# A change to a kernel

A Trainium2 kernel in Tile. Each change is traced through the code before it is run; then its result is given, and at the end why.

## The inputs

From the reference program:

~~~python
D_MODEL = 1024
BATCH = 1
SEQ = 512
DEPTH = 2
GRID_W = 64
CTX_LEN = 256
EPS = 1e-6
N_MIXERS = 3
POOL_SLOT, ATTN_SLOT, SGU_SLOT = 0, 1, 2
N_POOL_LAYERS = len(range(POOL_SLOT, DEPTH, N_MIXERS))
N_ATTN_LAYERS = len(range(ATTN_SLOT, DEPTH, N_MIXERS))
N_SGU_LAYERS = len(range(SGU_SLOT, DEPTH, N_MIXERS))
CTX_LAST_READER = max([i for i in range(DEPTH) if i % N_MIXERS == ATTN_SLOT], default=-1)
POOL_WINDOWS = (2, 4, 8, 16)
POOL_GROUPS = len(POOL_WINDOWS)
POOL_CH = D_MODEL // POOL_GROUPS
HEAD_DIM = 64
N_Q_HEADS = D_MODEL // HEAD_DIM
N_KV_HEADS = 4
Q_PER_KV = N_Q_HEADS // N_KV_HEADS
Q_DIM = N_Q_HEADS * HEAD_DIM
KV_DIM = N_KV_HEADS * HEAD_DIM
QKV_DIM = Q_DIM + 2 * KV_DIM
ROPE_THETA = 10000.0
ROPE_AXIS_DIM = HEAD_DIM // 2
Q_BLOCK = 128
CHUNK = 128
SGU_WIDTH = D_MODEL
SGU_CH = 128
SGU_GROUPS = SGU_WIDTH // SGU_CH
N_EXPERT_GROUPS = 4
EXPERTS_PER_GROUP = 4
N_EXPERTS = N_EXPERT_GROUPS * EXPERTS_PER_GROUP
TOPK_IN_GROUP = 2
D_EXPERT = 256
def setup_inputs(seed=0):
    out = dict(first_inputs(seed))
    for name, value in second_inputs(seed + 1).items():
        if name != "x":
            out[name + "_2"] = value
    return out
def setup_inputs(seed=0):
    import zlib
    import numpy as np
    out = dict(_drawn_inputs(seed))
    spreads = {}
    factors = {'norm1_g': 4.539,
     'pool_ls': 3.415,
     'attn_qg': 8.0,
     'attn_kg': 8.0,
     'moe_brg': 20.754,
     'moe_bre': 37.401,
     'norm2_g': 6.733,
     'pool_b': 3.188,
     'ffn_conv_b_2': 20.933,
     'norm_gains_2': 4.614}
    for name, (base, spread) in spreads.items():
        noise = np.random.default_rng([zlib.crc32(name.encode()), seed]).standard_normal(out[name].shape)
        drawn = base * np.exp(spread * noise) if base else spread * noise
        out[name] = __import__('jax').numpy.asarray(drawn.astype(out[name].dtype))
    for name, factor in factors.items():
        out[name] = (out[name] * factor).astype(out[name].dtype)
    return out
~~~

## The kernel

This version passes the check below. Parts that the changes do not touch are left out, as marked.

~~~python
import math
import numpy as np
import concourse.bass as bass
import concourse.mybir as mybir
from concourse.masks import make_identity
F32 = mybir.dt.float32
F32R = mybir.dt.float32r
F16 = mybir.dt.float16
BF16 = mybir.dt.bfloat16
I32 = mybir.dt.int32
AF = mybir.ActivationFunctionType
ALU = mybir.AluOpType
AX = mybir.AxisListType
ds = bass.ds
D = 1024
NCH = 8
T = 512
TC = 256
EPS = 1e-6
NEG = -1e30
NEXP = 16
# ... lines 22 to 36 left out
def build(tc, A, out, stop=None, dbg=None):
    nc = tc.nc
    V, S, G, PE = nc.vector, nc.scalar, nc.gpsimd, nc.tensor
    import contextlib
    es = contextlib.ExitStack()
    const = es.enter_context(tc.tile_pool(name="const", bufs=1))
# ... lines 43 to 46 left out
    t2p = es.enter_context(tc.tile_pool(name="t2", bufs=10))
    s8p = es.enter_context(tc.tile_pool(name="s8", bufs=10))
    smp = es.enter_context(tc.tile_pool(name="sm", bufs=1))
    psp = es.enter_context(tc.tile_pool(name="ps", bufs=8, space=bass.MemoryType.PSUM))
    drp = es.enter_context(tc.tile_pool(name="dr", bufs=1, space=bass.MemoryType.DRAM))
    ph = K()
    class phase:
        def __init__(self, **n):
            self.n = n
# ... lines 56 to 67 left out
    def PS(dt=F32):
        return psp.tile([128, 512], dt, tag="ps", name=nm("ps"))
# ... lines 70 to 78 left out
    def t2(dt=F32, n=512):
        return t2p.tile([128, 516], dt, tag="t2", name=nm("t2"))[:, 0:n]
    def s8r():
        return s8(F32R)
    def tv(shape, dt=F32):
        n = math.prod(shape)
        t = t2p.tile([128, 516 if dt == F32 else 1032], dt, tag="t2", name=nm("tv"))[:, 0:n]
        ax = "abcd"[: len(shape)]
        return t.rearrange(f"p ({' '.join(ax)}) -> p {' '.join(ax)}", **dict(zip(ax, shape)))
    def t2r():
        return t2p.tile([128, 516], F32R, tag="t2", name=nm("t2r"))[:, 0:512]
# ... lines 90 to 95 left out
    mm = PE.matmul
# ... lines 97 to 100 left out
    zero1 = const.tile([128, 1], F32, name="zero1")
    V.memset(zero1, 0.0)
    ones = const.tile([128, 1], F32, name="ones")
    V.memset(ones, 1.0)
    ones128 = const.tile([128, 128], F32, name="ones128")
    V.memset(ones128, 1.0)
    def vc(name, i=0, n=1):
        o = _VEC[name] + i
        return vec[:, o : o + n]
    def dump(name, ap):
        if dbg is not None and name in dbg:
            nc.sync.dma_start(dbg[name], ap)
    x = pers.tile([128, NCH, T], F32, name="x")
    xc = pers.tile([128, NCH, TC], F32, name="xc")
    for h in range(2):
        nc.sync.dma_start(x[:, 4 * h : 4 * h + 4, :], A["xT"][:, 4 * h : 4 * h + 4, :])
    def transpose(dst, src, idt=None):
        PE.transpose(dst, src, ident if idt is None else idt)
    epst = const.tile([128, 1], F32, name="epst")
    V.memset(epst, EPS)
    def rstd_from(ss, scale, shape, tag, o=None):
        wide_ = shape[1] > 32
        def tmp(sfx):
            return t2(n=shape[1]) if wide_ else sm(shape, tag=tag + sfx)
        r = tmp("_r")
        S.activation(r, ss, AF.Sqrt, scale=scale, bias=epst)
        y = tmp("_y")
        V.reciprocal(y, r)
        q = tmp("_q")
        V.scalar_tensor_tensor(q, y, -0.5, y, op0=ALU.mult, op1=ALU.mult)
        V.tensor_scalar(r, ss, scale, EPS, op0=ALU.mult, op1=ALU.add)
        V.tensor_tensor(q, q, r, op=ALU.mult)
        if o is None:
# ... lines 134 to 166 stand in the diff
        lo = lop.tile([128, 1024], F32R, tag="lo", name=nm("lo"))
        S.copy(hi[:, :n], raw)
        eng = G if nsplit[0] % 4 == 3 else V
        nsplit[0] += 1
        eng.tensor_tensor(lo[:, :n], raw, hi[:, :n], op=ALU.subtract)
        return hi, lo
    nraw = [0]
    ring = []
    def load_raw(src, n=2048):
        slots = [rawp] * 3
        if getattr(ph, "rawx", None) is not None:
            slots.append(ph.rawx)
        slots += ring
        pool = slots[nraw[0] % len(slots)]
        nraw[0] += 1
        raw = pool if pool in ring else pool.tile([128, 2048], F32, tag="raw", name=nm("raw"))
        d = nc.sync.dma_start(raw[:, :n], src)
        tc.keep_in_program_order(d)
        return raw
    def mm3(ps, ahi, alo, bhi, blo, start, stop):
        mm(ps, ahi, bhi, start=start, stop=False)
        mm(ps, ahi, blo, start=False, stop=False)
        mm(ps, alo, bhi, start=False, stop=stop)
    cs = const.tile([128, NCH, 32], F32, name="cs")
    V.memset(cs, 0.0)
    S.activation(cs[:, :, 0], vc("c", 0, 8), AF.Silu)
    S.activation(cs[:, :, 1], vc("c_ctx", 0, 8), AF.Silu)
    mod = [pers.tile([128, 48, 2], F32, name=f"mod{l}") for l in range(2)]
    def adaln_block(l, nb):
        adaln_mm(l, nb)
        adaln_end(l, nb)
    adps = {}
    def adaln_mm(l, nb):
        ps = adps[l, nb] = PS()
        for u in range(2):
            raw = load_raw(A["wmod"][l, nb, :, 2048 * u : 2048 * u + 2048])
            for kk in range(4):
                mm(ps[32 * kk : 32 * kk + 32, :], cs[:, 4 * u + kk, :], raw[:, 512 * kk : 512 * kk + 512],
                   start=(u == 0), stop=(u == 1), tile_position=(0, 32 * kk))
    def adaln_end(l, nb):
        ev = t2()
        S.copy(ev, adps.pop((l, nb)))
        pt = PS()
        for b in range(4):
            transpose(pt[:, b * 128 : b * 128 + 128], ev[:, b * 128 : b * 128 + 128])
        m = mod[l][:, 4 * nb : 4 * nb + 4, :]
        V.reduce_sum(m, pt.rearrange("p (b g r) -> p b r g", g=4, r=32)[:, :, 0:2, :], axis=AX.X)
        V.tensor_tensor(m, m, vc("b_mod", 48 * l + 4 * nb, 4).rearrange("p (b o) -> p b o", o=1).to_broadcast([128, 4, 2]),
                        op=ALU.add)
    def gain_mod(l, normname, chunk, r, tag):
        a = sm([128, 8], tag=tag)
        V.scalar_tensor_tensor(a, mod[l][:, 8 * chunk : 8 * chunk + 8, r], 1.0, vc(normname, 8 * l, 8),
                               op0=ALU.add, op1=ALU.mult)
        return a
    def shift(l, chunk, r):
        return mod[l][:, 8 * chunk : 8 * chunk + 8, r]
# ... lines 223 to 225 left out
    rows = [(x, T, 0), (xc, TC, 1)]
    corr = const.tile([128, 4, 16], F32, name="corr")
    S.dma_start(corr, A["corr"])
# ... lines 229 to 237 left out
    def stats(r):
        xr, n, _ = rows[r]
        ss = SumSq(n)
        for c in range(NCH):
            ss.add(xr[:, c, :])
        return ss
    def half_cols(r, h):
        a = sm([128, 4], tag=f"a1_{r}{h}")
        V.scalar_tensor_tensor(a, mod[0][:, 8 + 4 * h : 12 + 4 * h, r], 1.0, vc("norm1_g", 4 * h, 4),
                               op0=ALU.add, op1=ALU.mult)
        return a
    def half_gate(r, h):
        g_ = sm([128, 4], tag=f"gl{r}{h}")
        V.tensor_tensor(g_, mod[0][:, 16 + 4 * h : 20 + 4 * h, r], vc("pool_ls", 4 * h, 4), op=ALU.mult)
        b_ = sm([128, 4], tag=f"glb{r}{h}")
        V.tensor_tensor(b_, g_, vc("pool_b", 4 * h, 4), op=ALU.mult)
        return g_, b_
    rb, a1, gl, pooled = {}, {}, {}, {}
    ssq = [SumSq(T), SumSq(TC)]
    hps = {}
    def pool_pre(r, g):
        xr, n, _ = rows[r]
        hps[r, g] = []
        for k in range(2):
            c = 2 * g + k
            hp = wide()
            V.memset(hp[:, 0:8], 0.0)
            V.memset(hp[:, 8 + n : 16 + n], 0.0)
            tmp = t2()
            V.scalar_tensor_tensor(tmp[:, :n], xr[:, c, :], a1[r, c // 4][:, c % 4 : c % 4 + 1], rb[r][:, :n],
                                   op0=ALU.mult, op1=ALU.mult)
            S.activation(hp[:, 8 : 8 + n], tmp[:, :n], AF.Identity, bias=shift(0, 0, r)[:, c : c + 1])
            hps[r, g].append(hp)
    def pool_win(r, g):
# ... lines 272 to 277 stand in the diff
            lo_, hi_ = 0, n + 16
            for stp in range(g + 1):
# ... lines 280 to 295 stand in the diff
            ps_p.append(p)
        pooled[r, g] = ps_p
    def pool_back(r, g):
        xr, n, _ = rows[r]
        ps_p = pooled.pop((r, g))
        g_, b_ = gl[r, g // 2]
        for f in range(2):
            c = 2 * g + f
            ps = PS()
            for k in range(2):
                mm(ps[:, :n], poolw[:, (2 * g + k) * 256 + f * 128 : (2 * g + k) * 256 + f * 128 + 128],
                   ps_p[k][:, :n], start=(k == 0), stop=(k == 1))
            ev = t2()
            S.activation(ev[:, :n], ps[:, :n], AF.Identity, scale=g_[:, c % 4 : c % 4 + 1], bias=b_[:, c % 4 : c % 4 + 1])
            G.tensor_tensor(xr[:, c, :], xr[:, c, :], ev[:, :n], op=ALU.add)
    def pool_sq(r, g):
        for f in range(2):
            ssq[r].add(rows[r][0][:, 2 * g + f, :])
    rowi = const.tile([128, 128], F32, name="rowi")
    coli = const.tile([128, 1], F32, name="coli")
    rowi_i = t2p.tile([128, 516], I32, tag="t2", name="rowi_i")[:, 0:128]
    coli_i = t2p.tile([128, 516], I32, tag="t2", name="coli_i")[:, 0:1]
    G.iota(rowi_i, pattern=[[1, 128]], base=0, channel_multiplier=0)
    G.iota(coli_i, pattern=[[0, 1]], base=0, channel_multiplier=1)
    V.tensor_copy(rowi, rowi_i)
    V.tensor_copy(coli, coli_i)
    tri = const.tile([128, 128], BF16, name="tri")
    V.tensor_scalar(tri, rowi, coli, None, op0=ALU.is_gt)
    onesb = const.tile([128, 128], BF16, name="onesb")
    V.memset(onesb, 1.0)
    pri = const.tile([128, 4], F32, name="pri")
    V.tensor_scalar(pri, rowi[:, 0:4], -1.0, 4.0, op0=ALU.mult, op1=ALU.add)
# ... lines 328 to 335 left out
    def moe_start(l, segs, cap):
        st = K()
        st.l, st.cap = l, cap
        st.segs, st.ntb = [], 0
# ... lines 340 to 344 left out
        st.h2d = drp.tile([st.ntb * 128, D], F32, name=f"h2d{l}")
        st.ytok = drp.tile([2 * st.ntb * 128 + 128, D], F32, name=f"ytok{l}")
        st.LG = gsm([128, st.ntb, 20], tag="LG")
        st.wr = gsm([128, NCH, 32], tag="wr")
        S.dma_start(st.wr, A["wr"][:, l])
        st.trs = []
# ... lines 351 to 354 left out
    def moe_chunk(st, i, c):
# ... lines 356 to 362 left out
        mm(q.psl[32 * k : 32 * k + 32, : q.n], st.wr[:, c, :], hch(q, c), start=(c < 4), stop=(c >= 4),
           tile_position=(0, 32 * k))
    def moe_shift(st, i):
        q = st.segs[i]
        b2 = shift(st.l, 3, q.r)
        pc = PS()
        for c in range(NCH):
            mm(pc[:, 0:20], b2[:, c : c + 1].to_broadcast([128, 128]), st.wr[:, c, 0:20],
               start=(c == 0), stop=(c == NCH - 1))
        q.cst = gsm([128, 1, 20], tag=f"cst{i}")
        V.tensor_tensor(q.cst[:, 0, :], pc[:, 0:20], rbias[:, st.l, :], op=ALU.add)
        q.b2r = half("b2")
        for h_ in range(2):
            pt = PS()
            for c in range(4):
                transpose(pt[:, c * 128 : c * 128 + 128], b2[:, 4 * h_ + c : 4 * h_ + c + 1].to_broadcast([128, 128]))
            S.copy(q.b2r[:, 512 * h_ : 512 * h_ + 512], pt)
    def moe_close(st, i, ss):
        q = st.segs[i]
        n, nb = q.n, q.nb
        ev = t2()
        S.copy(ev[:, :n], q.psl[:, :n])
        q.rs = ss.compact(f"n2_{q.r}")
        pt = PS()
        for b in range(nb):
            transpose(pt[:, b * 128 : b * 128 + 128], ev[:, b * 128 : b * 128 + 128])
        lg = st.LG[:, q.tb0 : q.tb0 + nb, :]
        V.reduce_sum(lg, pt[:, :n].rearrange("p (b q m) -> p b m q", q=4, m=32)[:, :, 0:20, :], axis=AX.X)
        V.tensor_tensor(lg, lg, bc(q.rs.rearrange("p (b o) -> p b o", o=1), [128, nb, 20]), op=ALU.mult)
        V.tensor_tensor(lg, lg, bc(q.cst, [128, nb, 20]), op=ALU.add)
        def tr(b):
            ht = half("ht")
            for h_ in range(2):
                pt = PS()
                for c in range(4):
                    transpose(pt[:, c * 128 : c * 128 + 128], hch(q, 4 * h_ + c)[:, b * 128 : b * 128 + 128])
                S.activation(ht[:, 512 * h_ : 512 * h_ + 512], pt, AF.Copy, scale=q.rs[:, b : b + 1])
            G.tensor_tensor(ht, ht, q.b2r, op=ALU.add)
            G.dma_start(st.h2d[(q.tb0 + b) * 128 : (q.tb0 + b) * 128 + 128, :], ht)
        st.trs += [lambda b=b: tr(b) for b in range(nb)]
# ... lines 403 to 409 stand in the diff
        nblk = NEXP + nov
        N = ntb
        eb = ebase[cap]
        moe_tr(st, 2)
        gl_ = LG[:, :, 0:4]
        el_ = LG[:, :, 4:20]
        def first_max(src, tagp):
            m = gsm([128, N], tag=tagp + "m")
            V.reduce_max(m, src, axis=AX.X)
            oh = gsm([128, N, 4], tag=tagp + "o")
            V.tensor_tensor(oh, src, bc(m.rearrange("p (n o) -> p n o", o=1), [128, N, 4]), op=ALU.is_ge)
            V.tensor_tensor(oh, oh, bc(pri.rearrange("p (o j) -> p o j", o=1), [128, N, 4]), op=ALU.mult)
            m2 = gsm([128, N], tag=tagp + "p")
            V.reduce_max(m2, oh, axis=AX.X)
            V.tensor_tensor(oh, oh, bc(m2.rearrange("p (n o) -> p n o", o=1), [128, N, 4]), op=ALU.is_equal)
            return m, oh
        gm, goh = first_max(gl_, "g")
        prod = tv([N, 4, 4])
        V.tensor_tensor(prod, el_.rearrange("p n (g j) -> p n j g", j=4),
                        bc(goh.rearrange("p n (o g) -> p n o g", o=1), [128, N, 4, 4]), op=ALU.mult)
        ein = gsm([128, N, 4], tag="ein")
        V.reduce_sum(ein, prod, axis=AX.X)
        v1, oh1 = first_max(ein, "a")
        e2 = gsm([128, N, 4], tag="e2")
        V.scalar_tensor_tensor(e2, oh1, NEG, ein, op0=ALU.mult, op1=ALU.add)
        v2, oh2 = first_max(e2, "b")
        M = gsm([128, 2, N, 16], tag="M")
        for j, o_ in enumerate((oh1, oh2)):
            V.tensor_tensor(M[:, j].rearrange("p n (g i) -> p n g i", g=4),
                            bc(goh.rearrange("p n (g o) -> p n g o", o=1), [128, N, 4, 4]),
                            bc(o_.rearrange("p n (o i) -> p n o i", o=1), [128, N, 4, 4]), op=ALU.mult)
        Mb = gsm([128, N, 16], BF16, tag="Mb")
# ... lines 442 to 444 left out
        mm(psn[:, 0 : N * 16], tri, Mb.rearrange("p n e -> p (n e)"), start=True, stop=(N == 1))
        for b in range(N - 1):
            for b2_ in range(b + 1, N):
                mm(pos_ps[:, b2_, :], onesb, Mb[:, b, :], start=False, stop=(b == N - 2 and b2_ == N - 1))
        pcn = PS()
        for b in range(N):
            mm(pcn[:, 0:16], onesb, Mb[:, b, :], start=(b == 0), stop=(b == N - 1))
# ... lines 452 to 459 left out
        V.reduce_sum(nob, nobc, axis=AX.X)
        inc = gsm([128, 16], tag="inc")
        V.tensor_tensor_scan(inc, nob, zero1.to_broadcast([128, 16]), 0.0, op0=ALU.add, op1=ALU.add)
        ovb = gsm([128, 16], tag="ovb")
        V.tensor_tensor(ovb, inc, nob, op=ALU.subtract)
# ... lines 465 to 469 left out
        V.tensor_scalar(sl, pos, float(cap), None, op0=ALU.is_ge)
        V.tensor_tensor(sl, sl, bc(ovb.rearrange("p (o e) -> p o e", o=1), [128, N, 16]), op=ALU.mult)
        V.tensor_tensor(pos, pos, bc(eb[:, 0:16].rearrange("p (o e) -> p o e", o=1), [128, N, 16]), op=ALU.add)
        V.tensor_tensor(sl, sl, pos, op=ALU.add)
# ... lines 474 to 476 left out
        V.reduce_sum(slf, pm, axis=AX.X)
# ... lines 478 to 481 left out
        V.reduce_sum(blk, ge, axis=AX.X)
        lo_f = gsm([128, 2, N], tag="lo_f")
        V.scalar_tensor_tensor(lo_f, blk, -float(cap), slf, op0=ALU.mult, op1=ALU.add)
        V.tensor_scalar(lo_f, lo_f, float(cap), None, op0=ALU.add)
# ... lines 486 to 491 left out
        for j in range(2):
            ohr = t2p.tile([128, 1032], F16, tag="t2", name=nm("ohr"))[:, 0 : N * 128].rearrange("p (n r) -> p n r", r=128)
            V.tensor_tensor(ohr, bc(rowi.rearrange("p (o r) -> p o r", o=1), [128, N, 128]),
                            bc(lo_f[:, j, :].rearrange("p (n o) -> p n o", o=1), [128, N, 128]), op=ALU.is_equal)
            for b in range(N):
                mm(ptab[:, 0 : 2 * nblk], ohr[:, b, :], ohb[:, j * N + b].rearrange("p a n -> p (a n)"),
# ... lines 498 to 530 left out
        def gather_rows(dst, col):
            G.indirect_dma_start(out=dst, out_offset=None, in_=h2d[:, :],
                                 in_offset=bass.IndirectOffsetOnAxis(ap=col, axis=0))
        def scatter_rows(col, src):
            G.indirect_dma_start(out=ytok[:, :], out_offset=bass.IndirectOffsetOnAxis(ap=col, axis=0),
# ... lines 536 to 557 left out
        def gate_up(e):
            xx = xs_.pop(e)
            pg = PS()
            for u in range(2):
                for s_, (hi, lo) in enumerate(wgu.pop((e, u))):
# ... lines 563 to 567 left out
            sg = t2()
# ... lines 569 to 595 left out
        def diags():
            for i in range(N // 2):
                t = t2()
                G.tensor_tensor(t.rearrange("p (n t) -> p n t", n=4),
# ... lines 600 to 606 left out
        for e in range(NEXP + 1):
            if e + 1 < NEXP:
# ... lines 609 to 611 left out
            if e < NEXP:
# ... lines 613 to 615 left out
            if e + 3 < NEXP:
# ... lines 617 to 621 left out
            if e == NEXP - 2:
                diags()
            for f in side.get(e, ()):
                f()
        nov_r = nc.values_load(ovi[0:1, nov : nov + 1], min_val=0, max_val=nov)
        with tc.For_i(0, nov_r, 1) as i:
            eid = nc.sync.value_load(ovi[0:1, ds(i, 1)], min_val=0, max_val=15)
            ic = gsm([128, 1], I32, tag="ic")
            nc.sync.dma_start(ic[0:cap, :], idx[0:cap, ds(i + NEXP, 1)])
            oc = gsm([128, 1], I32, tag="oc")
            nc.sync.dma_start(oc[0:cap, :], dst[0:cap, ds(i + NEXP, 1)])
# ... lines 633 to 642 left out
            for u in range(2):
                raw = rawp.tile([128, 2048], F32, tag="raw", name=nm("raw"))
                nc.sync.dma_start(raw, A["mgu"][l, ds(eid, 1), :, 2048 * u : 2048 * u + 2048].rearrange("a p c -> p (a c)"))
                for kk in range(4):
                    k = 4 * u + kk
                    mm(pg[0:cap, :], xt[:, k * cap : k * cap + cap], raw[:, 512 * kk : 512 * kk + 512],
                       start=(k == 0), stop=(k == 7))
            sg = t2()
            S.activation(sg[0:cap, 0:256], pg[0:cap, 0:256], AF.Silu)
            V.tensor_tensor(sg[0:cap, 256:512], sg[0:cap, 0:256], pg[0:cap, 256:512], op=ALU.mult)
            pt = PS()
            for k in range(2):
                transpose(pt[:, k * cap : k * cap + cap], sg[0:cap, 256 + k * 128 : 384 + k * 128], ident[0:cap, 0:cap])
            hh = t2()
            S.copy(hh[:, 0 : 2 * cap], pt[:, 0 : 2 * cap])
            raw = rawp.tile([128, 2048], F32, tag="raw", name=nm("raw"))
            nc.sync.dma_start(raw, A["mdn"][l, ds(eid, 1)].rearrange("a p c -> p (a c)"))
            yt = s8()
            for nb_ in range(2):
                py = PS()
                for k in range(2):
                    mm(py[0:cap, :], hh[:, k * cap : k * cap + cap],
                       raw[:, 1024 * k + 512 * nb_ : 1024 * k + 512 * nb_ + 512], start=(k == 0), stop=(k == 1))
                S.copy(yt[0:cap, 512 * nb_ : 512 * nb_ + 512], py[0:cap, :])
            scatter_rows(oc[0:cap, :], yt[0:cap, 0:1024])
        left.clear()
        ring.clear()
        todo = [(q, b) for q in segs[::-1] for b in range(q.nb)]
        def fetch(q, b):
            y = s8()
            tb = q.tb0 + b
            nc.sync.dma_start(y.rearrange("p (j d) -> p j d", j=2),
                              ytok[0 : 2 * NT, :].rearrange("(j t) d -> t j d", j=2)[tb * 128 : tb * 128 + 128])
            return y
        ys = [fetch(*a) for a in todo]
        for i, (q, b) in enumerate(todo):
            y = ys[i]
            per = 512 // q.n
# ... lines 681 to 687 stand in the diff
                reg = q.bank[c // per][:, (c % per) * q.n : (c % per) * q.n + q.n]
                for j in range(2):
                    mm(reg[:, b * 128 : b * 128 + 128], y[:, 1024 * j + c * 128 : 1024 * j + c * 128 + 128],
                       dw[2 * (q.tb0 + b) + j], start=(j == 0), stop=(j == 1))
                if b == q.nb - 1:
                    V.scalar_tensor_tensor(q.xr[:, c, :], reg, g2[:, c : c + 1], q.xr[:, c, :], op0=ALU.mult, op1=ALU.add)
                    if chunk:
                        chunk(q.r, c)
# ... lines 696 to 703 stand in the diff
    for b in range(6):
        V.tensor_scalar(tidc[:, b : b + 1], coli, 128.0 * b, None, op0=ALU.add)
    tidc2, spill = {}, {}
    for n_ in (6, 4):
        t_ = const.tile([128, 2 * n_, 2], F32, name=f"tidc2_{n_}")
        for j in range(2):
            V.tensor_copy(t_[:, n_ * j : n_ * j + n_, 0], tidc[:, 0:n_])
            V.tensor_scalar(t_[:, n_ * j : n_ * j + n_, 1], tidc[:, 0:n_], 128.0 * n_ * j + 1.0, None, op0=ALU.add)
        tidc2[n_] = t_
        p_ = const.tile([128, 1], F32, name=f"spill{n_}")
        V.tensor_scalar(p_, coli, 256.0 * n_ + 1.0, None, op0=ALU.add)
# ... lines 715 to 765 stand in the diff
    if stop == "pool":
        phs.close()
        es.close()
        return
    class Slabs:
        def __init__(self, nch, n=T):
            self.n = n
            self.per = 2048 // n
            nt = -(-nch // self.per)
            self.h = [s8r() for _ in range(nt)]
            self.l = [s8r() for _ in range(nt)]
        def _ap(self, ts, c):
            o = (c % self.per) * self.n
            return ts[c // self.per][:, o : o + self.n]
        def hi(self, c):
            return self._ap(self.h, c)
        def lo(self, c):
            return self._ap(self.l, c)
        def __call__(self, c):
            return self.hi(c), self.lo(c)
    def norm_split(r, ss):
        xr, n, _ = rows[r]
        rbp = bcast(ss.compact(f"n1_{r}"), n)
        a_ = gain_mod(1, "norm1_g", 1, r, f"a1_{r}")
        b_ = shift(1, 0, r)
        h = Slabs(NCH, n)
        for c in range(NCH):
            tmp = t2()
            V.scalar_tensor_tensor(tmp[:, :n], xr[:, c, :], a_[:, c : c + 1], rbp[:, :n], op0=ALU.mult, op1=ALU.mult)
            S.activation(h.hi(c), tmp[:, :n], AF.Identity, bias=b_[:, c : c + 1])
            V.scalar_tensor_tensor(h.lo(c), tmp[:, :n], b_[:, c : c + 1], h.hi(c), op0=ALU.add, op1=ALU.subtract)
        return h
    later = lambda l, nb: lambda: adaln_block(l, nb)
# ... lines 799 to 806 stand in the diff
    dump("sb0", xc)
    if stop == "moe0":
        es.close()
        return
    def units(kc):
        o, k = [], 0
        while k < kc:
            o.append((k, min(4, kc - k)))
            k += 4
        return o
    def nothing():
        pass
    def gemm_fm(wsrc, blocks, kc, rhs, consume, n=T, fill=nothing, first=None):
        us = units(kc)
        for nb in blocks:
            banks = [None] * 4
            for ui, (k0, nk) in enumerate(us):
                raw = load_raw(wsrc(nb)[:, k0 * 512 : (k0 + nk) * 512], nk * 512)
                parts = []
                for s_ in range(nk // 2):
                    hi, lo = split_w(raw[:, 1024 * s_ : 1024 * s_ + 1024])
                    for kk in range(2):
                        parts.append((k0 + 2 * s_ + kk, hi, lo, kk * 512))
                def one(f, part):
                    k, hi, lo, o = part
                    if banks[f] is None:
                        banks[f] = PS()
                    sl_ = slice(o + f * 128, o + f * 128 + 128)
                    bh, bl = rhs(k)
                    mm3(banks[f][:, :n], hi[:, sl_], lo[:, sl_], bh, bl, k == 0, k == kc - 1)
                if ui == len(us) - 1:
                    for f in range(4):
                        for part in parts:
                            one(f, part)
                        if first is not None:
                            first()
                            first = None
# ... lines 844 to 868 left out
    def gemm_tm(wsrc, blocks, kc, lhs, ntb, consume, fill=nothing, first=None):
        us = units(kc)
        for nb in blocks:
            banks = [PS() for _ in range(ntb)]
            for ui, (k0, nk) in enumerate(us):
# ... lines 874 to 884 left out
                if last:
                    for tb in range(ntb):
                        for part in parts:
                            one(tb, part)
                        if first is not None:
                            first()
                            first = None
# ... lines 892 to 902 left out
    rope = t2().rearrange("p (t a e) -> p t a e", a=2, e=64)
# ... lines 904 to 917 left out
    def head_rstd(ps, nh):
        w = nh * 64
        q = t2()
        S.activation(q[:, :w], ps[:, :w], AF.Square)
        v = sm([128, nh], tag=f"hv{nh}")
        V.reduce_sum(v, q[:, :w].rearrange("p (h e) -> p h e", e=64), axis=AX.X)
        return rstd_from(v, 1.0 / 64, [128, nh], f"hn{nh}")
    def head_norm(ps, nh, rs=None, eng=V):
        w = nh * 64
        if rs is None:
            rs = head_rstd(ps, nh)
        qn = t2()
        eng.tensor_tensor(qn[:, :w].rearrange("p (h e) -> p h e", e=64), ps[:, :w].rearrange("p (h e) -> p h e", e=64),
                          bc(rs.rearrange("p (h o) -> p h o", o=1), [128, nh, 64]), op=ALU.mult)
        return qn
    def apply_rope(dst, qn, nh, j, tb, eng=V):
        w = nh * 64
        ra = t2()
        eng.tensor_tensor(ra[:, :w].rearrange("p (h e) -> p h e", e=64), qn[:, :w].rearrange("p (h e) -> p h e", e=64),
                          bc(rc[:, j, tb : tb + 1, :], [128, nh, 64]), op=ALU.mult)
        rb_ = t2()
        for hf in range(2):
# ... lines 940 to 942 left out
            eng.tensor_tensor(dst_, src, bc(tbl, [128, nh, 2, 16]), op=ALU.mult)
        G.tensor_tensor(dst, ra[:, :w], rb_[:, :w], op=ALU.add)
    def kv_out(tb0, lat):
        def f(nb, tb, ps):
            qn = head_norm(ps, 4)
            if lat:
                apply_rope(kview[:, tb0 + tb, :], qn, 4, 1, tb)
            else:
                V.tensor_tensor(kview[:, tb0 + tb, :].rearrange("p (h e) -> p h e", e=64),
                                qn[:, 0:256].rearrange("p (h e) -> p h e", e=64),
                                bc(qkg[:, 1:2, :], [128, 4, 64]), op=ALU.mult)
            S.copy(vview[:, tb0 + tb, :], ps[:, 256:512])
        return f
    def q_rest(nb, tb, src, rs, eng):
        qn = head_norm(src, 8, rs, eng)
        qr = t2()
        apply_rope(qr, qn, 8, 0, tb, eng)
# ... lines 960 to 962 left out
        G.tensor_tensor(q4[:, :, 64:128], qv, q4[:, :, 0:64], op=ALU.subtract)
    qlater = {}
    def q_out(nb, tb, ps):
# ... lines 966 to 969 left out
        rs = gsm([128, 8], tag=f"qrs{tb}")
        V.tensor_copy(rs, head_rstd(ps, 8))
        S.copy(raw, ps)
        qlater[tb] = (raw, rs)
    KTs, QTs = {}, {}
    def k_stack(kvh):
# ... lines 976 to 979 left out
        G.tensor_copy(kv4[:, :, 64:128], kv4[:, :, 0:64])
        G.tensor_tensor(kv4[:, :, 128:192], ksrc, kv4[:, :, 0:64], op=ALU.subtract)
        G.memset(kv4[:, :, 192:256].bitcast(F32), 0.0)
# ... lines 983 to 990 left out
    gemm_tm(wq, [1], 8, lat_h, 4, q_out, first=lambda: k_stack(0))
# ... lines 992 to 1011 left out
    def scores(t):
# ... lines 1013 to 1016 left out
        mm(pa, qsl, KT[:, 0:512], start=True, stop=False)
        mm(pa, qsl, KT[:, 768:1280], start=False, stop=True)
        mm(pb[:, 0:256], qsl, KT[:, 512:768], start=True, stop=False)
        mm(pb[:, 0:256], qsl, KT[:, 1280:1536], start=False, stop=True)
# ... lines 1021 to 1056 left out
    def pv(t):
# ... lines 1058 to 1063 left out
        for kc in range(6):
            mm(po[o : o + 64, qb * 128 : qb * 128 + 128], vview[:, kc, (hd // 4) * 64 : (hd // 4) * 64 + 64],
               PT[:, kc * 128 : kc * 128 + 128], start=(kc == 0), stop=(kc == 5), tile_position=(0, o))
    nrm = {}
    def norm_a(c):
# ... lines 1069 to 1072 left out
        rdx = t2()
# ... lines 1074 to 1076 left out
    def norm_b(c):
# ... lines 1078 to 1081 left out
        rdb = t2()
        S.copy(rdb, pr_)
        V.tensor_tensor(och(c), po_.pop(c), rdb, op=ALU.mult)
    for i in range(3):
        k_trans(0, i)
    q_trans(0)
    NT_ = 64
    LT, LV = 2, 3
    for t in range(NT_ + LV + 3):
        if t < NT_:
            scores(t)
        if 0 <= t - LT < NT_:
            p_trans(t - LT)
            p_evac_b(t - LT)
        if t < NT_:
            maxima(t)
        if 0 <= t - LT < NT_:
            p_evac_a(t - LT)
        if t < NT_:
            exps(t)
        u = t - LV
        if 0 <= u < NT_:
            pv(u)
            if u % 8 == 7:
                norm_a(u // 8)
        if u >= 8 and u % 8 == 1:
            norm_b(u // 8 - 1)
        if t < NT_:
            hd, qb = divmod(t, 4)
            if qb == 2 and hd < 15:
                q_trans(hd + 1)
            kv, w = divmod(t, 16)
            if kv < 3 and w == 5:
# ... lines 1115 to 1122 stand in the diff
    phs.enter_context(phase(rawx=1, g=1))
    mst = moe_start(1, rows[:1], 96)
    moe_shift(mst, 0)
    g1 = shift(1, 2, 0)
    ss1 = SumSq(T)
    def wo_out(c, ps):
        V.scalar_tensor_tensor(x[:, c, :], ps, g1[:, c : c + 1], x[:, c, :], op0=ALU.mult, op1=ALU.add)
        moe_chunk(mst, 0, c)
        ss1.add(x[:, c, :])
    def split_to(src):
        ph_, pl_ = t2r(), t2r()
        S.copy(ph_, src)
        V.tensor_tensor(pl_, src, ph_, op=ALU.subtract)
        return ph_, pl_
    gemm_8(A["wo"], 8, lambda k: split_to(och(k)), wo_out)
    dump("xa1", x)
    if stop == "attn":
        phs.close()
        es.close()
        return
    def gains(i, j, c):
        return vc("gains", 32 * i + 8 * j + c)
    def split_x(c, h, i, j):
        S.activation(h.hi(c), x[:, c, :], AF.Copy, scale=gains(i, j, c))
        V.scalar_tensor_tensor(h.lo(c), x[:, c, :], gains(i, j, c), h.hi(c), op0=ALU.mult, op1=ALU.subtract)
    ring.extend(s8() for _ in range(4))
    hs.clear()
    def to_block2(r, c):
        if c == 0:
            hs["h"] = Slabs(NCH)
        split_x(c, hs["h"], 0, 0)
    moe_close(mst, 0, ss1)
    moe_run(mst, {0: [later(1, 10)], 1: [later(1, 11)]}, chunk=to_block2, done=lambda r, ss: hs.update(ss=ss))
    phs.close()
    dump("xb1", x)
    if stop == "moe1":
        es.close()
        return
    def token_factor(ss, tag):
        rs = ss.compact(tag)
        rbp = bcast(rs, T)
        rb_ = smp.tile([128, T], F32, tag="rb4", name=nm("rbs"))
        S.copy(rb_, rbp)
        return rs, rb_
    class Mout:
        def __init__(self):
            self.t = [s8(), s8()]
            self.ss = SumSq(T)
        def ch(self, c):
            return self.t[c // 4][:, (c % 4) * 512 : (c % 4) * 512 + 512]
        def take(self, c, ps):
# ... lines 1174 to 1183 stand in the diff
            if nxt:
                split_x(c, h, *nxt)
                ss.add(x[:, c, :])
            else:
                nc.sync.dma_start(out[:, c, :], x[:, c, :])
        return h, ss
    def conv_ffn(i, h, ss):
        tf = {}
        def first():
            tf["b"] = token_factor(ss, "ff")[1]
        prod = [s8() for _ in range(6)]
        def pch(k):
            return prod[k // 4][:, (k % 4) * 512 : (k % 4) * 512 + 512]
        gate = {}
        def conv(ch, ps):
            w = lambda t_: vc("conv_w", 132 * i + 44 * t_ + ch)
            hh = t2()
            V.tensor_tensor(hh[:, 0:T], ps, tf["b"], op=ALU.mult)
            a = t2()
            S.activation(a[:, 0:T], hh[:, 0:T], AF.Identity, scale=w(2), bias=vc("conv_b", 44 * i + ch))
            V.scalar_tensor_tensor(a[:, 1:T], hh[:, 0 : T - 1], w(1), a[:, 1:T], op0=ALU.mult, op1=ALU.add)
            V.scalar_tensor_tensor(a[:, 2:T], hh[:, 0 : T - 2], w(0), a[:, 2:T], op0=ALU.mult, op1=ALU.add)
            return a
        def take(nb, f, ps):
            ch = _ff_chunk(nb, f)
            a = conv(ch, ps)
            if f < 2:
                S.activation(a[:, 0:T], a[:, 0:T], AF.Silu)
                gate[f] = a
            else:
                V.tensor_tensor(pch(2 * nb + f - 2), gate[f - 2][:, 0:T], a[:, 0:T], op=ALU.mult)
        gemm_fm(lambda nb: A["up"][i, nb], range(11), 8, h, take, first=first)
        def rhs(k):
            ph_, pl_ = t2r(), t2r()
            S.copy(ph_[:, 0:T], pch(k))
            V.tensor_tensor(pl_[:, 0:T], pch(k), ph_[:, 0:T], op=ALU.subtract)
            return ph_[:, 0:T], pl_[:, 0:T]
# ... lines 1221 to 1225 left out
    h, ss = hs["h"], hs["ss"]
    tf = {}
    def first():
        tf["c"], tf["b"] = token_factor(ss, "sb")
# ... lines 1230 to 1252 left out
    def sb_front(qd, ti):
# ... lines 1254 to 1256 left out
        for (pl, hh), qb, o in tiles[ti]:
# ... lines 1258 to 1261 left out
            mm(pz[:, o : o + n], qq, kk, start=True, stop=True)
        s1 = ph.t2x.tile([128, 516], F32, tag="t2x", name=nm("s1"))[:, 0:512] if ti < 6 else t2()
        s2 = t2()
        S.activation(s1, pz, AF.Sigmoid, scale=-0.125)
        S.activation(s2, pz, AF.Sigmoid, scale=0.125)
        sc = t2(n=516)
        for si, (hd, qb, o) in enumerate(tiles[ti]):
            n = (qb + 1) * 128
            dg = slice(o + qb * 128, o + qb * 128 + 128)
            for tl, fv in ((s1, 1.0), (s2, 0.0)):
                G.affine_select(out=tl[:, dg], in_=tl[:, dg], pattern=[[-1, 128]], compare_op=ALU.is_gt,
                                fill=fv, base=0, channel_multiplier=1)
            so = o + si
            G.memset(sc[:, so + n : so + n + 1], 1.0)
# ... lines 1276 to 1279 left out
    def sb_trans(qd, pl, ti):
        pt = PS()
        at = t2()
# ... lines 1283 to 1290 left out
    def sb_values(qd, pl, hh):
# ... lines 1292 to 1296 left out
        for kb in range(4):
# ... lines 1298 to 1300 left out
            mm(po[64 * hh : 64 * hh + 64, kb * 128 : 512], vt, at[:, o : o + n],
# ... lines 1302 to 1305 left out
    for qd in range(4):
        for j, ti in enumerate(order):
# ... lines 1308 to 1317 left out
        def f():
            for _ in range(per):
                if len(work) - len(steps) < n:
                    steps.pop(0)()
        return f
    gemm_tm(lambda nb: A["sbqkv"][nb], range(4, 6), 8, hl, 4, v_out, first=first)
# ... lines 1324 to 1350 left out
    h, ss = sandwich(m, 0, 1, (0, 2))
    dump("xc0", x)
    m = conv_ffn(0, h, ss)
    h, ss = sandwich(m, 0, 3, (1, 0))
# ... lines 1355 to 1360 left out
    def first():
        tf["c"], tf["b"] = token_factor(ss, "dl")
# ... lines 1363 to 1368 left out
    for g in range(3):
        pb_ = PS()
        mm(pb_[0:8, 0:384], relb[:, 8 * g : 8 * g + 8], oh[:, g, :], start=True, stop=True)
        bv = t2()
# ... lines 1373 to 1389 left out
    def dil_gemm(g, fill=nothing, hook=None):
# ... lines 1391 to 1397 left out
        gemm_fm(lambda nb: A["dilqkv"][nb], [g, 3 + g], 8, h, qk_out, first=hook, fill=fill)
# ... lines 1399 to 1407 left out
    def dil_steps(g):
# ... lines 1409 to 1418 left out
        def scores(hd):
# ... lines 1420 to 1425 left out
            for tl in tiles:
                pz = PS()
                for qb, o, n in tl:
                    k1 = qb * 128 + 128
                    mm(pz[:, o : o + n], qh[:, qb * 128 : qb * 128 + 128], kh[:, k1 - n : k1], start=True, stop=True)
                st = t2()
# ... lines 1432 to 1449 left out
        def trans(hd):
            ats[hd] = []
            for ti, (tl, st) in enumerate(zip(tiles, sts.pop(hd))):
# ... lines 1453 to 1456 left out
                at = t2()
                (S.copy if (hd + ti) % 2 else V.tensor_copy)(at[:, 0:w], pt[:, 0:w])
                ats[hd].append(at)
        def values(hd):
# ... lines 1461 to 1464 left out
            for tl, at in zip(tiles, ats.pop(hd)):
                for qb, o, n in tl:
                    for j in range(n // 128):
                        kb = qb + 1 - n // 128 + j
                        mm(po[64 * hh : 64 * hh + 64, qb * 128 : qb * 128 + 128],
# ... lines 1470 to 1481 left out
    class Feed:
        def __init__(self, steps, skip=0):
            self.steps = list(steps)
            self.skip = skip
# ... lines 1486 to 1493 left out
    dil_gemm(0, hook=first)
    rsp = sm([128, 4], tag="rsp")
    rbt = t2()
# ... lines 1497 to 1532 left out
        V.tensor_tensor(wg[g], wg[g], rds, op=ALU.mult)
    oS = Slabs(4)
    ots = {}
    def comb_a(c):
        ots[c] = []
        for g in range(3):
            wx = t2()
# ... lines 1540 to 1547 left out
    def comb_b(c):
        a, b_, d = ots.pop(c)
        G.tensor_tensor(a, a, b_, op=ALU.add)
        V.tensor_tensor(a, a, d, op=ALU.add)
        S.copy(byres(oS.hi(c)), res(a))
        V.tensor_tensor(byres(oS.lo(c)), res(a), byres(oS.hi(c)), op=ALU.subtract)
# ... lines 1554 to 1560 left out
    h, ss = sandwich(m, 1, 1, (1, 2))
    dump("xc1", x)
    m = conv_ffn(1, h, ss)
# ... lines 1564 to 1572 left out
def _cols(v):
    return np.ascontiguousarray(v.reshape(-1, 128).T)
# ... lines 1575 to 1579 left out
def layout(i):
    f = {k: np.asarray(v) for k, v in i.items()}
    o = {}
    o["xT"] = np.ascontiguousarray(f["x"][0].T.reshape(8, 128, T).transpose(1, 0, 2))
    o["ctxT"] = np.ascontiguousarray(f["ctx"][0].T.reshape(8, 128, TC).transpose(1, 0, 2))
# ... lines 1585 to 1612 left out
    t = np.arange(T)
# ... lines 1614 to 1618 left out
    corr = np.ones((128, 4, 16), np.float32)
    for g in range(4):
        w = 2 << g
        for t in range(8):
            corr[:, g, t] = w / float(min(t + w // 2, T) - max(t - w // 2, 0))
            tt = T - 8 + t
            corr[:, g, 8 + t] = w / float(min(tt + w // 2, T) - max(tt - w // 2, 0))
    o["corr"] = corr
    oh = np.zeros((33, 3, 384), np.float32)
    for g, (step, r, mx) in enumerate(((1, 1, 128), (1, 4, 127), (4, 4, 127))):
# ... lines 1629 to 1633 left out
def kernel(**inputs):
# ... lines 1635 to 1642 left out
    out = nc.dram_tensor("out_0_dram", (128, 8, T), F32, kind="ExternalOutput").ap()
# ... lines 1644 to 1647 left out
    return np.ascontiguousarray(got.transpose(1, 0, 2).reshape(D, T).T)[None]
~~~

## The check

Each version is built for the chip and then run in the instruction-level simulator with its race detector on. The run must end, and the outputs must be finite and agree with the reference within bounds. A version can fail by a data race, a semaphore race, a deadlock, NaN or inf, wrong values, a read of memory that it has not written, or a refusal by the build. The simulator fills memory that was never written with NaN and refuses most reads of bytes that still belong to an earlier tile. Tile gives a tile its slot at its first write; tiles of one tag take their slots in the order in which the code first writes them, while other ready work may be reordered; a deadlock over slots is found when the kernel is built.

## Change 1, to the kernel above

~~~diff
--- before.py
+++ after.py
@@ -134,33 +134,31 @@
             o = sm(shape, tag=tag + "_o")
         V.scalar_tensor_tensor(o, q, 1.5, y, op0=ALU.add, op1=ALU.mult)
         return o
-    def rms_compact(acc, n, tag):
-        nb = n // 128
-        ps = PS()
-        for b in range(nb):
-            mm(ps[:, b : b + 1], acc[:, b * 128 : b * 128 + 128], ones, start=True, stop=True)
-        return rstd_from(ps[:, :nb], 1.0 / D, [128, nb], tag)
     def bcast(r, n):
         ps = PS()
         for b in range(n // 128):
             transpose(ps[:, b * 128 : b * 128 + 128], r[:, b : b + 1].to_broadcast([128, 128]))
         return ps
     class SumSq:
-        def __init__(self, n, eng=None):
-            self.acc = t2()
-            self.n = n
-            self.first = True
-            self.eng = eng or V
+        def __init__(self, n, engs=(V, G)):
+            self.n, self.engs, self.acc, self.k = n, engs, {}, 0
         def add(self, ap):
-            if self.first:
-                S.activation(self.acc[:, : self.n], ap, AF.Square)
-                self.first = False
+            i = self.k % len(self.engs)
+            self.k += 1
+            if i not in self.acc:
+                self.acc[i] = t2()
+                S.activation(self.acc[i][:, : self.n], ap, AF.Square)
             else:
                 q = t2()
                 S.activation(q[:, : self.n], ap, AF.Square)
-                self.eng.tensor_tensor(self.acc[:, : self.n], self.acc[:, : self.n], q[:, : self.n], op=ALU.add)
+                self.engs[i].tensor_tensor(self.acc[i][:, : self.n], self.acc[i][:, : self.n], q[:, : self.n], op=ALU.add)
         def compact(self, tag):
-            return rms_compact(self.acc, self.n, tag)
+            nb, na = self.n // 128, len(self.acc)
+            ps = PS()
+            for b in range(nb):
+                for i in range(na):
+                    mm(ps[:, b : b + 1], self.acc[i][:, b * 128 : b * 128 + 128], ones, start=(i == 0), stop=(i == na - 1))
+            return rstd_from(ps[:, :nb], 1.0 / D, [128, nb], tag)
     nsplit = [0]
     def split_w(raw, n=1024):
         hi = hip.tile([128, 1024], F32R, tag="hi", name=nm("hi"))
@@ -272,6 +270,7 @@
         xr, n, _ = rows[r]
         w = 2 << g
         ps_p = []
+        E = G if r else V
         for k in range(2):
             hp = hps[r, g][k]
             cur = hp
@@ -280,16 +279,16 @@
                 nx = wide()
                 if stp == 0:
                     lo_ += 1
-                    V.tensor_tensor(nx[:, lo_:hi_], cur[:, lo_ - 1 : hi_ - 1], cur[:, lo_:hi_], op=ALU.add)
+                    E.tensor_tensor(nx[:, lo_:hi_], cur[:, lo_ - 1 : hi_ - 1], cur[:, lo_:hi_], op=ALU.add)
                 else:
                     dlt = 1 << (stp - 1)
                     lo_ += dlt
                     hi_ -= dlt
-                    V.tensor_tensor(nx[:, lo_:hi_], cur[:, lo_ - dlt : hi_ - dlt], cur[:, lo_ + dlt : hi_ + dlt],
+                    E.tensor_tensor(nx[:, lo_:hi_], cur[:, lo_ - dlt : hi_ - dlt], cur[:, lo_ + dlt : hi_ + dlt],
                                     op=ALU.add)
                 cur = nx
-            V.tensor_tensor(cur[:, 8:16], cur[:, 8:16], corr[:, g, 0:8], op=ALU.mult)
-            V.tensor_tensor(cur[:, n : n + 8], cur[:, n : n + 8], corr[:, g, 8:16], op=ALU.mult)
+            E.tensor_tensor(cur[:, 8:16], cur[:, 8:16], corr[:, g, 0:8], op=ALU.mult)
+            E.tensor_tensor(cur[:, n : n + 8], cur[:, n : n + 8], corr[:, g, 8:16], op=ALU.mult)
             p = t2()
             V.scalar_tensor_tensor(p[:, :n], cur[:, 8 : 8 + n], 1.0 / w, hp[:, 8 : 8 + n],
                                    op0=ALU.mult, op1=ALU.subtract)
@@ -403,7 +402,7 @@
     def moe_tr(st, n):
         for _ in range(min(n, len(st.trs))):
             st.trs.pop(0)()
-    def moe_run(st, side={}, after={}, chunk=None, done=None):
+    def moe_run(st, side={}, chunk=None, done=None):
         l, segs, cap, ntb, LG, h2d, ytok = st.l, st.segs, st.cap, st.ntb, st.LG, st.h2d, st.ytok
         NT = ntb * 128
         nov = (2 * NT) // cap
@@ -681,7 +680,7 @@
             g2 = shift(l, 5, q.r)
             if b == 0:
                 q.bank = {}
-                ss = SumSq(q.n, G)
+                ss = SumSq(q.n)
             for c in range(NCH):
                 if c // per not in q.bank:
                     q.bank[c // per] = PS()
@@ -696,8 +695,6 @@
                     ss.add(q.xr[:, c, :])
             if b == q.nb - 1:
                 done(q.r, ss)
-            for f in after.get(i, ()):
-                f()
     rowi1 = const.tile([128, 32], F32, name="rowi1")
     V.tensor_scalar(rowi1, rowi[:, 0:32], 1.0, None, op0=ALU.add)
     tidc = const.tile([128, 6], F32, name="tidc")
@@ -715,51 +712,50 @@
         spill[n_] = p_
     sss = [stats(0)]
     adaln_block(0, 0)
-    rb[0] = bcast(rms_compact(sss[0].acc, T, "n1_0"), T)
+    rb[0] = bcast(sss[0].compact("n1_0"), T)
     sss.append(stats(1))
     adaln_block(0, 2)
     for r in range(2):
         a1[r, 0] = half_cols(r, 0)
     seq = [(0, 0), (0, 1), (1, 0), (1, 1), (0, 2), (0, 3), (1, 2), (1, 3)]
     pool_pre(*seq[0])
-    rb[1] = bcast(rms_compact(sss[1].acc, TC, "n1_1"), TC)
+    rb[1] = bcast(sss[1].compact("n1_1"), TC)
     mst = moe_start(0, rows, 128)
-    adorder = [4, 1, 3, 5, 8, 9, 6, 7, 10, 11]
+    adorder = [4, 1, 3, 5, 8, 9, 6, 7]
     ready = []
     for i in range(len(seq) + 2):
-        if i < len(adorder):
+        if 1 <= i <= 8:
+            adaln_end(0, adorder[i - 1])
+        if i == 1:
+            for r in range(2):
+                gl[r, 0] = half_gate(r, 0)
+        if i == 3:
+            for r in range(2):
+                a1[r, 1] = half_cols(r, 1)
+        if i == 4:
+            for r in range(2):
+                gl[r, 1] = half_gate(r, 1)
+        if i < 8:
             adaln_mm(0, adorder[i])
+        if 1 <= i <= len(seq):
+            pool_back(*seq[i - 1])
         if i + 1 < len(seq):
             pool_pre(*seq[i + 1])
         if i < len(seq):
             pool_win(*seq[i])
-        if 1 <= i <= len(seq):
-            pool_back(*seq[i - 1])
         if i >= 2:
             pool_sq(*seq[i - 2])
             ready.append(seq[i - 2])
-        if i < len(adorder):
-            adaln_end(0, adorder[i])
-        if i == 0:
-            for r in range(2):
-                gl[r, 0] = half_gate(r, 0)
-        if i == 2:
-            for r in range(2):
-                a1[r, 1] = half_cols(r, 1)
-        if i == 3:
-            for r in range(2):
-                gl[r, 1] = half_gate(r, 1)
         if i >= 6:
             for _ in range(min(3, len(ready))):
                 r, g = ready.pop(0)
                 for c in (2 * g, 2 * g + 1):
                     moe_chunk(mst, r, c)
-        if i == 7:
+        if i == 8:
             moe_shift(mst, 0)
-            moe_shift(mst, 1)
-        if i == 8:
             moe_close(mst, 0, ssq[0])
             moe_tr(mst, 2)
+            moe_shift(mst, 1)
     moe_close(mst, 1, ssq[1])
     dump("xa0", x)
     dump("sa0", xc)
@@ -799,8 +795,9 @@
     hs = {}
     def to_layer1(r, ss):
         hs[r] = norm_split(r, ss)
-    moe_run(mst, {2: [later(1, 0)], 4: [later(1, 2)], 6: [later(1, 1)], 8: [later(1, 3)]},
-            {i: [later(1, 4 + i)] for i in range(4)}, done=to_layer1)
+    side = {2 + 2 * i: [later(*b)] for i, b in enumerate([(1, 0), (1, 2), (1, 1), (1, 3), (0, 10), (0, 11)])}
+    side[NEXP] = [later(1, 4), later(1, 5), later(1, 6)]
+    moe_run(mst, side, done=to_layer1)
     hx, hc = hs[0], hs[1]
     phs.close()
     dump("xb0", x)
@@ -1115,8 +1112,8 @@
                 k_stack(kv + 1)
             if kv < 3 and w in (8, 9, 11):
                 k_trans(kv + 1, {8: 0, 9: 1, 11: 2}[w])
-            if t in (20, 36):
-                adaln_block(1, 8 + t // 36)
+            if t in (20, 36, 52):
+                adaln_block(1, 7 + t // 26)
             if t < 28 and t % 7 == 3:
                 q_rest(1, t // 7, *qlater[t // 7], G)
     phs.close()
@@ -1174,10 +1171,10 @@
             self.ss.add(ps)
             V.tensor_copy(self.ch(c), ps)
     def sandwich(m, i, j, nxt):
-        rs = rms_compact(m.ss.acc, T, "sw")
+        rs = m.ss.compact("sw")
         rbp = bcast(rs, T)
         h = Slabs(NCH) if nxt else None
-        ss = SumSq(T, G) if nxt else None
+        ss = SumSq(T) if nxt else None
         for c in range(NCH):
             V.scalar_tensor_tensor(m.ch(c), m.ch(c), gains(i, j, c), rbp, op0=ALU.mult, op1=ALU.mult)
             V.tensor_tensor(x[:, c, :], x[:, c, :], m.ch(c), op=ALU.add)
~~~

### Trace

1. Hunks in order.
 - `rms_compact` goes. `SumSq` keeps up to two accumulators (tag `t2`, 10 slots), allocated in `add`, one added by V and one by G. `compact` sums them in one PSUM column.
 - `pool_win`: the adds and corrections of row 1 move to G.
 - `moe_run` loses `after`, and its `SumSq` now uses both engines.
 - Prologue: `adaln_end` is one trip later, `pool_back` runs before `pool_pre`/`pool_win`, blocks 10 and 11 leave `adorder`, and `moe_shift(mst, 1)` follows `moe_close(mst, 0, ...)`.
 - Layer-0 `side` gets (0,10), (0,11), and three blocks at e=16.
 - Attention calls `adaln_block` at t = 20, 36, 52.
 - `sandwich` uses `compact` and the new `SumSq`.

2. SumSq arithmetic. Eight `add` calls give i = 0,1,0,1,...; k=0 and k=1 write acc[0] and acc[1] by `S.activation(self.acc[i][:, : self.n], ap, AF.Square)`. Later trips add a fresh `q`. No accumulator is read before it is written, and only columns below n are read. For TC, `compact` reads b = 0,1, which is 256 columns and all written. All eight squares enter once.

3. Does the interleaving of `start` in one bank lose a partial sum? For column b the sequence is i=0 with start=True, then i=1 with start=False, stop=True, and only then column b+1. The Trainium skill's PSUM page says a first matmul clears the bits of the whole bank on its quadrants, but not the data. Column b is finished when column b+1 clears. Column b's second matmul follows its own first with no clear between, and matmuls complete in program order. It adds. Closed.

4. Does G get a PSUM operand? `Mout.take` calls `self.ss.add(ps)`, but in `add` ps is read only by `S.activation`. `engs[i].tensor_tensor` takes acc and q, both `t2` SBUF tiles. In `pool_win`, `hp`/`nx` come from `wide()` and are memset and sliced as SBUF tiles, and `corr` is a const SBUF tile. The final `scalar_tensor_tensor` stays on V. Legal on both counts.

5. G neighbours. The GPSIMD page warns that consecutive Pool instructions do not order different cores. Each elementwise instruction here reads the same partitions it writes, since only free offsets shift (`cur[:, lo_ - dlt : ...]`), so that warning about different cores does not apply here. Tile also tracks the dependences V memset to G add, S activation to G add, and G result to V. The adds write a new `nx`. The two corrections are in place with identical source and destination ranges. No race.

6. adaln blocks in the prologue. Block nb fills mod columns 4nb..4nb+3. Ends at i=1..8 are 4, 1, 3, 5, 8, 9, 6, 7. Matmuls are at i=0..7, each one trip before its end, so `adps.pop` always finds its key.
 - i=1: block 4 ends, `half_gate(r,0)` reads 16..19, then `pool_back(seq[0])` uses `gl[0,0]`. Written first.
 - i=2: block 1. i=3: block 3, then `half_cols(r,1)` reads 12..15. `pool_pre(seq[4])`=(0,2) also runs at i=3, after them, and needs shift columns 4..7 from block 1. Present.
 - i=4: block 5, `half_gate(r,1)`. The first use is `pool_back(seq[4])` at i=5. Present.
 - i=5, 6: blocks 8 and 9 (chunk 4, the second norm's scale). The first `moe_chunk` is at i=6, after the end of 9. The lines that form its gain are left out, but both blocks exist by then.
 - i=7, 8: blocks 6 and 7 (chunk 3). `moe_shift` at i=8 comes after both. Does `moe_chunk` read chunk 3 earlier? The printed design adds the shift separately through `q.cst` and `q.b2r`; the gain lines of `moe_chunk` are not printed.

7. moe_close(0) at i=8. `ready` holds 5 entries at i=6 and pops (0,0),(0,1),(1,0). At i=7 it pops (1,1),(0,2),(0,3). At i=8 it pops (1,2), at i=9 (1,3). So segment 0 has all eight chunks at i=8, and `ssq[0]` got its last add for (0,3) (seq[5]) at i=7. `moe_tr(mst, 2)` runs only segment-0 closures, whose `b2r` and `rs` are set. Segment 1's shift comes before `moe_close(mst, 1, ...)` after the loop. `half` is left out, but layer 1 already uses the order b2 then ht for one segment.

8. Remaining blocks. `side` keys 2,4,6,8,10,12 hold (1,0),(1,2),(1,1),(1,3),(0,10),(0,11), and key 16 holds (1,4),(1,5),(1,6). The loop is `range(NEXP + 1)`, so e=16 is reached. `g2 = shift(l, 5, q.r)` for layer 0 needs blocks 10 and 11, and it is read after the expert loop. `norm_split` needs (1,0..3), done. Attention: 7 + 20//26 = 7, 7 + 36//26 = 8, 7 + 52//26 = 9. `g1` needs 4 and 5, `moe_shift(mst,0)` of layer 1 needs 6 and 7, and its chunk gain needs 8 and 9. (1,10) and (1,11) stay in the layer-1 side. All 24 blocks appear exactly once: layer 0 has 0 and 2, the eight of `adorder`, 10 and 11; layer 1 has 0..3, 4..6, 7..9, 10 and 11.

9. PSUM slots (8). In the loop the long holders are rb[0] and rb[1] (last read by `pool_pre` at i=6), the two `psl` banks from i=6, and one `adps` bank across a trip. At i=6 that is 5, plus a transient pt or pool_back ps, making 6 or 7. At i=8 rb is finished, `psl` takes 2, and `moe_shift` takes pc and pt. This fits. At e=16, each adaln block takes a bank and a pt after the expert work of that trip.
 In the combine, segment x has per = 512//512 = 1, so it holds 8 banks; the removed `after` calls no longer ask for more there.

10. t2 slots (10). Prologue: sss[0] 2, compacted, then sss[1] 2, compacted. In the loop ssq[0] and ssq[1] hold 4, `ps_p` holds 2 across to the next `pool_back`, and tmp, ev, q are short. While `pool_win` runs, the old p pair has already been consumed by the earlier `pool_back`. Peak is about 7 or 8.
 Combine: diag tiles N//2 = 3, one SumSq 2, q 1, and `norm_split` tmp 1. The previous segment's accumulators are released by its `compact`. conv_ffn: incoming ss 2 until `first`, then gates 2, hh and a 2, making 4.

11. Does `gemm_8` with `split_to` exceed ten? Its body is left out. A 2048-column raw tile holds two k of 1024 columns, which suggests 4 split tiles per unit, plus 2 accumulators and a q, for 7. An unprinted deeper prefetch could be tighter by the one added slot. This is unresolved but not shown as a fault.

12. Raw loads at e=16. `load_raw` may choose a `ring` tile; the matmuls read it at once, and the later `ring.clear()` follows in program order. `keep_in_program_order` sits on DMAs whose slots free through earlier instructions. No cycle appears. Whether hidden weight loads hold ring data across side calls is not printed, but the last weights are already consumed by e=16's side call, which runs after that trip's expert work.

13. Stale names. Every printed use of `rms_compact`, `.acc` as a tile, `SumSq(..., G)` and `after` is converted. `token_factor` already uses `ss.compact(tag)`, and `corr` is a const tile.

14. Weighing. No printed line gives a fault. The riskiest new access is the two-accumulator sum in one PSUM column, closed by `start=(i == 0), stop=(i == na - 1)` inside the b loop. Next is the late blocks 6 and 7, closed by `moe_shift` at i == 8 after `adaln_end`. The remaining risk is a slot shortage of tag `t2` in unprinted code. The forecast is a pass.

Verdict before the run: it passes the check (chance of passing: 86 in 100).

### Result

The version passed the check.

## Why change 1 passed

A near version read memory that it had not written, or went out of bounds:

~~~text
RuntimeError: Attempt to read data for sbuf tensor mod1_108 (id: 16) accessed memory that's uninitialized
~~~

From that version to this one:

~~~diff
--- before.py
+++ after.py
@@ -1114,5 +1114,5 @@
                 k_trans(kv + 1, {8: 0, 9: 1, 11: 2}[w])
             if t in (20, 36, 52):
-                adaln_block(1, 7 + t // 20)
+                adaln_block(1, 7 + t // 26)
             if t < 28 and t % 7 == 3:
                 q_rest(1, t // 7, *qlater[t // 7], G)
~~~

The place most easily broken is the coverage of `mod[1]`. `adaln_block(l, nb)` is what fills columns 4nb to 4nb+3, and layer 1's blocks are now spread over several places. Blocks 0 to 3 run in the layer-0 experts' side work, 4, 5 and 6 at `side[NEXP]`, and 10 and 11 in layer 1's side work. So attention must supply exactly 7, 8 and 9.

`adaln_block(1, 7 + t // 26)` at t = 20, 36, 52 gives 7 + 0, 7 + 1, 7 + 2. The near version's `7 + t // 20` gives 7 + 1, 7 + 1, 7 + 2, that is 8, 8, 9. Block 8 is computed twice and block 7 never, so columns 28 to 31 stay unwritten. `moe_shift(mst, 0)` then takes `shift(st.l, 3, q.r)`, columns 24 to 31, and its matmuls and transposes read them.

The message names `mod1_108` as uninitialized, which fits; it does not name the reader, which is likely `moe_shift`. The deciding rule comes from the code and the check: every column must be written before its first read.

The two accumulators also hold. In `compact`, `start=(i == 0), stop=(i == na - 1)` finishes one column before the next starts. By the Trainium skill's PSUM page, a start clears bits over the bank, not data.

On a chip. No chip run of this version is shown, and a pass in the simulator leaves that open.

The trace in hindsight. The forecast was right. Step 8 decided it: it worked out 7, 8 and 9 and accounted for all 24 blocks. Step 14 ranked other accesses as riskier, though the reason that matters was already in step 8.

Step 9 is false where it says "rb[0] and rb[1] (last read by `pool_pre` at i=6)". The last row-0 entry is `seq[5]`, so `rb[0]` is last read at i=4; only `rb[1]` is read at i=6. Its "At i=6 that is 5" should be 4: `rb[1]`, two `psl` banks and one `adps` bank.

Steps 11 and 12 rested on left-out lines (`gemm_8`, the expert weight loads). The pass settles that the build found no slot deadlock there.

To carry over. When a change redistributes numbered blocks among call sites, evaluate each index formula at every listed trip and check that the union covers every block before its first reader; an integer divisor can repeat one block and skip another.
